# A change to a kernel

A Trainium2 kernel in raw Bass. Each change is traced through the code before it is run; then its result is given, and at the end why.

## The inputs

From the reference program:

~~~python
D_MODEL = 1024
BATCH = 1
SEQ = 256
DEPTH = 2
D_MIX = D_MODEL
HEAD_DIM = 64
RET_HEADS = 4
RET_WIDTH = RET_HEADS * HEAD_DIM
RET_CHUNK = 128
ROPE_BASE = 10000.0
NSA_HEADS = 8
NSA_KV_HEADS = 2
NSA_GROUP = NSA_HEADS // NSA_KV_HEADS
NSA_WIDTH = NSA_HEADS * HEAD_DIM
NSA_KV_WIDTH = NSA_KV_HEADS * HEAD_DIM
CMP_LEN = 32
CMP_STRIDE = 16
SEL_LEN = 64
N_SELECT = 16
WINDOW = 512
NSA_QBLOCK = 64
N_BRANCH = 3
FORCE_SCORE = 1.0e4
LRU_WIDTH = D_MIX - RET_WIDTH - NSA_WIDTH
LRU_BLOCKS = 4
LRU_BLOCK_DIM = LRU_WIDTH // LRU_BLOCKS
CONV_WIDTH = 4
LRU_C = 8.0
DEEPNORM_ALPHA = (2.0 * DEPTH) ** 0.25
DEEPNORM_BETA = (8.0 * DEPTH) ** -0.25
LN_EPS = 1e-5
IN_SIZES = (RET_WIDTH,) * 4 + (NSA_WIDTH,) + (NSA_KV_WIDTH,) * 6 + (NSA_WIDTH, NSA_HEADS * N_BRANCH, LRU_WIDTH, LRU_WIDTH)
D_IN = sum(IN_SIZES)
IN_SPLIT_POINTS = tuple(int(v) for v in np.cumsum(IN_SIZES)[:-1])
DEPTH_2 = 1
GRID_W = 64
CTX_LEN = 256
EPS = 1e-6
MLSTM_HEADS = 4
MLSTM_DH = 128
MLSTM_CHUNK = 128
def setup_inputs(seed=0):
    out = dict(first_inputs(seed))
    for name, value in second_inputs(seed + 1).items():
        if name != "x":
            out[name + "_2"] = value
    return out
def setup_inputs(seed=0):
    import zlib
    import numpy as np
    out = dict(_drawn_inputs(seed))
    spreads = {}
    factors = {'lru_b_a': 8.0,
     'lru_b_x': 8.0,
     'norm_mix_g_2': 3.138,
     'mlstm_norm_g_2': 16.994,
     'attn_q_norm_g_2': 8.0,
     'attn_k_norm_g_2': 8.0,
     'attn_sink_2': 8.0,
     'norm_ffn_g_2': 4.5}
    for name, (base, spread) in spreads.items():
        noise = np.random.default_rng([zlib.crc32(name.encode()), seed]).standard_normal(out[name].shape)
        drawn = base * np.exp(spread * noise) if base else spread * noise
        out[name] = __import__('jax').numpy.asarray(drawn.astype(out[name].dtype))
    for name, factor in factors.items():
        out[name] = (out[name] * factor).astype(out[name].dtype)
    return out
~~~

## The kernel

This version passes the check below. Parts that the changes do not touch are left out, as marked.

~~~python
import concourse.bass as bass
from concourse import mybir
from contextlib import ExitStack
import numpy as np
F32 = mybir.dt.float32
I32 = mybir.dt.int32
U32 = mybir.dt.uint32
ALU = mybir.AluOpType
ACT = mybir.ActivationFunctionType
AX = mybir.AxisListType
P = 128
D = 1024
KC = D // P
S = 256
# ... lines 15 to 32 left out
NBANK = 6
NACC = 2
EH = 8
TOPK = 16
NKEY = 128
# ... lines 38 to 83 left out
    half = HD // 2
# ... lines 85 to 97 left out
    full = np.full((P, P), NEG)
# ... lines 99 to 102 left out
        at = C_MM + (d * TT + t) * 512
# ... lines 104 to 116 left out
def every(ap, n, axis=1):
    dims = [list(d) for d in ap.ap]
    dims.insert(axis, [0, n])
    return bass.AP(ap.tensor, ap.offset, dims)
def program(nc, a, out):
# ... lines 122 to 125 left out
    def sem(name):
        if name not in sems:
            sems[name] = ctx.enter_context(nc.semaphore(name))
        return sems[name]
    def sb(name, width, dt=F32):
        return ctx.enter_context(nc.sbuf_tensor(name, [P, width], dt))
    with ctx:
# ... lines 133 to 138 left out
        arena = sb("arena", ARENA)
# ... lines 140 to 145 left out
        def take(n, at=None):
# ... lines 147 to 162 left out
        chunks += [("br", 0, 0), ("br", 0, 1), ("wo2", 0, 0), ("pq", 0, 1), ("pq", 0, 2)]
        place = {c: (n % NW, n // NW) for n, c in enumerate(chunks)}
        IN_CONST, IN_ARENA = NW, NW + 1
        place[("wo2", 0, 1)] = (IN_CONST, 0)
        place[("pq", 0, 0)] = (IN_ARENA, 0)
        place[("pq", 0, 3)] = (IN_ARENA, 1)
        IN_GATED, GATED = NW + 2, 256 + 16
        place[("w2", 0, 2)] = (IN_GATED, 0)
        loads = chunks[:-2] + [("wo2", 0, 1), ("pq", 0, 0), ("pq", 0, 1), ("pq", 0, 2), ("pq", 0, 3)]
        loads.insert(loads.index(("wo", 1, 0)), ("w2", 0, 2))
        psum = [ctx.enter_context(nc.psum_tensor(f"bank{b}", [P, 512], F32)) for b in range(NBANK + NACC)]
        bank_full = [sem(f"bank_full{b}") for b in range(NBANK + NACC)]
        bank_free = [sem(f"bank_free{b}") for b in range(NBANK + NACC)]
# ... lines 176 to 178 left out
        xT = hT[:, :, S:2 * S]
# ... lines 180 to 254 left out
        h2 = take(TT * D).rearrange("p (t d) -> p t d", t=TT)
        pqT = take(16 * S).rearrange("p (l s) -> p l s", l=16)
        score = take(TT * 16 * NKEY).rearrange("p (t l n) -> p t l n", t=TT, l=16)
        cand = take(TOPK * TOPK)
        hot, hot_b = rt_b[:, 0:TOPK * TOPK], rt_b[:, TOPK * TOPK:2 * TOPK * TOPK]
        work, work_a, work_b = rt_a[:, 0:TOPK * TOPK], rt_a[:, 2 * NKEY:3 * NKEY], rt_a[:, 3 * NKEY:4 * NKEY]
        scaled = take(512)
        tops = take(2 * TOPK)
        topi = take(2 * TOPK).bitcast(U32)
        topf = take(2 * TOPK)
# ... lines 265 to 272 left out
        idx = take(2 * TOPK).bitcast(I32)
# ... lines 274 to 281 left out
        pair = ([arena[:, r * 2 * D:(r + 1) * 2 * D] for r in range(3)] + [take(2 * D) for _ in range(3)]
# ... lines 283 to 285 left out
                + [pqT.rearrange("p l s -> p (l s)")[:, 0:2 * D]]
                + [const[:, C_TRIL + 2 * D:C_TRIL + 4 * D]]
                + [score[:, 1].rearrange("p l n -> p (l n)")])
# ... lines 289 to 296 left out
        def values_nth(at):
            return sum(1 for n in range(APART, at + 1) if slot_of[n] == slot_of[at])
        def slots_in(chunk):
            p = place[chunk][0]
            return {IN_CONST: [6, 16], IN_ARENA: [1, 2]}.get(p, [7 + 2 * p, 8 + 2 * p])
        LAST_EARLY = 17
        freed_by = {n: ("wo2", 1, 1) for n in [5] + slots_in(("wo2", 0, 1))}
# ... lines 304 to 310 stand in the diff
            fresh += new_slots.get(n, [])
            if n == 70:
                last_score = last_user.pop(LAST_EARLY)
            if fresh:
                r = fresh.pop(0)
            else:
                r = min(last_user, key=last_user.get)
            slot_of.append(r)
            use_no.append(sum(1 for q in slot_of[:-1] if q == r))
            last_user[r] = n
        sub = hT[:, :, 0:S].rearrange("p k (j n) -> p k j n", j=2)
        pieces = {}
        plan = [(row, ("q", 1, n, 0)) for n, row in enumerate((1, 3, 5, 7))] + [(9, ("ps", 0, 1)), (11, ("pT", 1))]
# ... lines 324 to 328 left out
        plan += [(83, ("h2", 1, 0)), (85, ("ps", 1, 0)), (87, ("ps", 1, 1))]
# ... lines 330 to 346 left out
        sums = take_small(TT * 24).rearrange("p (t h b) -> p t h b", t=TT, h=8)
# ... lines 348 to 384 left out
        jobs = {}
# ... lines 386 to 390 left out
        def full(eng, name):
            j = jobs[name]
            eng.wait_ge(bank_full[j.bank], j.nth + 1)
            return psum[j.bank]
        def free(ins, name):
            ins.then_inc(bank_free[jobs[name].bank], 1)
        def taken(eng, name):
            j = jobs[name]
            eng.wait_ge(bank_free[j.bank], j.nth + 1)
# ... lines 400 to 428 left out
        def _(pe):
            def job(name, kind="rot"):
                n = count[kind]
                count[kind] += 1
                bank, nth = (n % NBANK, n // NBANK) if kind == "rot" else (NBANK + n % NACC, n // NACC)
                jobs[name] = Done(bank, nth)
                if nth:
                    pe.wait_ge(bank_free[bank], nth)
                return psum[bank]
            def finish(ins, name):
                ins.then_inc(bank_full[jobs[name].bank], 1)
            def weights(chunk):
                s = place[chunk][0]
                pe.wait_ge(w_full[s], 16 * arrival(chunk))
                return slot(chunk)
            def w_used(chunk, name):
                chunk_last[chunk] = name
            def project(name, lhs, w, cols):
                bank = job(name)
# ... lines 448 to 450 left out
                finish(ins, name)
            def project_t(bank, at, w, col, rhs, n_tok):
                for k in range(KC):
                    ins = pe.matmul(bank[:, at:at + n_tok], w[:, k, col:col + P], rhs[:, k, :],
                                    start=(k == 0), stop=(k == KC - 1))
                return ins
# ... lines 457 to 755 left out
            def attn_scores(p):
                t, r = rounds[p]
                for g in range(2):
                    half = slice(g * HD, (g + 1) * HD)
                    bank = job(("as", 2 * p + g))
                    finish(pe.matmul(bank[:, :], aqT[half, r, t * P:(t + 1) * P], akT[half, :], start=True, stop=True),
# ... lines 762 to 782 left out
            bank = job(("fc",))
# ... lines 784 to 787 left out
            finish(ins, ("fc",))
            taken(pe, ("aqT", 1))
            def attn_values(p):
                t, r = rounds[p]
                if r == 0:
                    job(("ao", t), "acc")
                bank = psum[jobs[("ao", t)].bank]
                for g in range(2):
                    taken(pe, ("aT_", 2 * p + g))
                for s in range(4):
                    for g in range(2):
                        half = slice(g * HD, (g + 1) * HD)
                        ins = pe.matmul(bank[half, r * P:(r + 1) * P], akv[:, s, P + g * HD:P + (g + 1) * HD],
                                        softT[:, p % 2, g * 512 + s * P:g * 512 + (s + 1) * P], start=(s == 0), stop=(s == 3))
                if r == 3:
                    finish(ins, ("ao", t))
            def branch_gate(n):
                c, q = n // 4, n % 4
                w = weights(("w2", 0, 6 + c)).rearrange("p (k c) -> p k c", k=KC)
                finish(project_t(job(("gate", n)), 0, w, q * P, hlT, S), ("gate", n))
                if n % 4 == 3:
                    w_used(("w2", 0, 6 + c), ("gate", n))
            def branch(name, src, half, t):
                wb = weights(("br", 0, half)).rearrange("p (k c) -> p k c", k=KC)
                k0 = 0 if name == "bm" else 4
                bank = job((name, half, t))
# ... lines 814 to 817 left out
                finish(ins, (name, half, t))
            def mlstm_scores(h):
                for t in range(TT):
                    bank = job(("qk", h, t))
                    finish(pe.matmul(bank[:, :], mqT[:, h, t * P:(t + 1) * P], mkT[:, h, :], start=True, stop=True),
# ... lines 823 to 845 left out
            def between(n):
                if n < 4:
                    branch_gate(12 + n)
                elif n < 8:
# ... lines 850 to 856 left out
            def mlstm_values(i):
                h, t = mitems[i]
                if h == 0:
                    job(("mo", t), "acc")
                bank = psum[jobs[("mo", t)].bank]
# ... lines 862 to 865 left out
                if h == MH - 1:
                    finish(ins, ("mo", t))
# ... lines 868 to 879 left out
            def out_rows(half, t):
                w = weights(("wo2", 0, half)).rearrange("p (k c) -> p k c", k=KC)
                bank = job(("wo2", half, t))
# ... lines 883 to 886 left out
                finish(ins, ("wo2", half, t))
                if t:
                    w_used(("wo2", 0, half), ("wo2", half, t))
            def key_scores(t, j):
                bank = job(("ps", t, j))
                for b in range(4):
                    l = 4 * j + b
                    ins = pe.matmul(bank[:, b * P:(b + 1) * P], pqT[:, l, t * P:(t + 1) * P], sub[:, l // 2, l % 2, :],
                                    start=True, stop=True)
                finish(ins, ("ps", t, j))
            def head_scores(h):
                taken(pe, ("pq0", h))
                bank = job(("ps0", h))
# ... lines 900 to 905 stand in the diff
            def head_queries(h):
# ... lines 907 to 921 stand in the diff
                for half in range(2):
                    transposes(("h2", t, half), [xT[:, 4 * half + j, t * P:(t + 1) * P] for j in range(4)])
            def queries(c, b, t):
                if (c, b, t) == (0, 0, 1):
                    for half in range(2):
                        taken(pe, ("pT", 1, half))
                w = weights(("pq", 0, c)).rearrange("p (k c) -> p k c", k=KC)
                finish(project_t(job(("pq", c, b, t)), 0, w, b * P, xT[:, :, t * P:(t + 1) * P], P), ("pq", c, b, t))
                if t and b == 3:
                    w_used(("pq", 0, c), ("pq", c, b, t))
            def key_scores_of(t, c):
                for b in range(4):
                    taken(pe, ("pq", c, b, t))
                key_scores(t, c)
            branch("ba", aT, 1, 1)
            latent_transposes(0)
            taken(pe, ("mT", 0))
            branch("bm", mT, 0, 0)
            branch("bm", mT, 1, 0)
            latent_transposes(1)
            out_rows(0, 0)
# ... lines 943 to 955 stand in the diff
            head_queries(1)
            head_scores(1)
            for t in range(TT):
                sums_of = [job(("pv", t, half), "rot" if t else "acc") for half in range(2)]
                for n in range(EH * TOPK):
                    at = t * EH * TOPK + n
                    pe.wait_ge(sem("diag_ready"), at + 1)
                    if at >= APART:
                        pe.wait_ge(sem(f"values_full{slot_of[at]}"), 16 * values_nth(at))
                    for half in range(2):
                        ins = pe.matmul(sums_of[half][:, :], diag[:, at % NDIAG, :], v_row[slot_of[at]][:, half * 512:(half + 1) * 512],
                                        start=(n == 0), stop=(n == EH * TOPK - 1), skip_group_check=True)
                        if n == EH * TOPK - 1 and half == 0:
                            finish(ins, ("pv", t, 0))
                    ins.then_inc(sem("row_used"), 1)
                    if at + 1 == ROWS or group_of[at + 1] != group_of[at]:
                        for piece in filler(group_of[at]):
                            if piece[0] == "q":
                                queries(*piece[1:])
                            elif piece[0] == "h2":
                                rows_back(1)
                            elif piece[0] == "pT":
                                modulated_transposes(1)
# ... lines 979 to 981 left out
        def _(sp):
            x_at = w_at = 0
            for n, (x_to, w_to) in enumerate(FIRST):
                if x_to > x_at:
                    sp.dma_start(xT[:, x_at:x_to, :], a["xT"][:, x_at:x_to, :]).then_inc(sem(f"in_xT{n}"), 16)
                w_part = slice(w_at * 512, w_to * 512)
                sp.dma_start(slot(("w1", 0, 1))[:, w_part], a["w1"][0, 1][:, w_part]).then_inc(sem(f"w_first{n}"), 16)
                x_at, w_at = x_to, w_to
            for chunk in loads:
                s, nth = place[chunk]
                if chunk == ("wo2", 0, 1):
                    sp.wait_ge(sem("mlstm_mu"), MH)
                elif chunk == ("w2", 0, 2):
                    sp.wait_ge(sem("y_lru"), DEPTH)
                elif chunk == ("pq", 0, 0):
                    full(sp, ("mo", 1))
                elif chunk == ("pq", 0, 3):
                    full(sp, chunk_last[("pq", 0, 0)])
                elif nth:
# ... lines 1001 to 1007 left out
                if chunk == ("w1", 0, 1):
                    continue
                src = {"cmp": lambda: a["cmp"][L], "w1": lambda: a["w1b"][L] if c == 4 else a["w1"][L, c if c < 4 else c - 1],
# ... lines 1011 to 1013 left out
                       "br": lambda: a["br"][c], "wo2": lambda: a["wo2"][c], "pq": lambda: a["pq"][c]}[kind]()
# ... lines 1015 to 1033 left out
                if chunk == ("pq", 0, 0):
                    sp.dma_start(hT[:, :, 0:S], a["sk"].rearrange("p (k c) -> p k c", k=KC)).then_inc(sem("in_sk"), 16)
# ... lines 1036 to 1056 left out
            for t in range(TT):
                for half in range(2):
                    c = slice(half * 512, (half + 1) * 512)
# ... lines 1060 to 1063 left out
        def _(act):
# ... lines 1065 to 1068 left out
            def copy(dst, src, scale=1.0):
                return act.activation(dst, src, ACT.Copy, scale=scale)
            def values_and_gates(tt):
                bank = full(act, ("akv", tt))
                copy(akv[:, tt, :], bank[:, 0:256])
                free(copy(gate_tok[:, tt, :], bank[:, 256:GATED]), ("akv", tt))
            def modulated(name, t, half, shift, j, at):
                bank = full(act, (name, t, half))
                for b in range(4):
                    k = 4 * half + b
                    ins = act.activation(hT[:, k, at + t * P:at + (t + 1) * P], bank[:, b * P:(b + 1) * P], ACT.Identity,
                                         scale=modT[:, shift + 1, k, j:j + 1], bias=modT[:, shift, k, j:j + 1])
                    if name == "pT" and t == 0 and b < 3:
                        ins.then_inc(sem(f"pT_columns{half}"), 1)
                free(ins, (name, t, half))
            def context(n):
                if n < 4:
                    bank = full(act, ("mkc", n))
                    free(copy(mkT[:, n, 0:S], bank[:, 0:S], K_SCALE), ("mkc", n))
                elif n < 8:
                    tt, half = divmod(n - 4, 2)
                    bank = full(act, ("mvc", n))
                    free(copy(mv[:, tt, half * S:(half + 1) * S], bank[:, 0:S]), ("mvc", n))
# ... lines 1092 to 1096 left out
            for L in range(DEPTH):
                for t, half in ((0, 0), (0, 1), (1, 0)) if L else ():
                    bank = full(act, ("xT", L, t, half))
                    free(copy(xT[:, 4 * half:4 * half + 4, t * P:(t + 1) * P], bank[:, :].rearrange("p (j s) -> p j s", j=4)),
# ... lines 1101 to 1190 left out
                for p in range(len(rounds)):
                    n = 2 * (rounds[p][0] + 1) * P
                    for g in range(2 if L == 0 else 1):
                        bank = full(act, ("nT", L, 2 * p + g))
                        free(copy(of_pair(probsT, p, g), bank[:, 0:n]), ("nT", L, 2 * p + g))
# ... lines 1196 to 1207 left out
                    if p in (4, 7):
                        t = rounds[p][1] // 3
                        bank = full(act, ("yT", L, t))
                        free(copy(yT[:, 0:2, t * P:(t + 1) * P],
                                  bank[:, 0:2 * P].rearrange("p (j s) -> p j s", j=2)), ("yT", L, t))
            for t in range(TT):
                act.wait_ge(sem("x_next"), TT * (DEPTH - 1) + t + 1)
                act.activation(hl[:, t, :], x3[:, t, :], ACT.Square, accum_out=sumsq[:, 2 + t:3 + t]).then_inc(sem("rms_sq"), 1)
                if t == 0:
                    for half in range(2):
                        modulated("hl", 0, half, 0, 0, S)
            for t in range(TT):
                if t:
                    modulated("hl", 1, 0, 0, 0, S)
# ... lines 1222 to 1226 left out
            for j in range(2):
                bank = full(act, ("mkl", j))
                free(copy(mkT[:, 2 * j:2 * j + 2, S:2 * S], bank[:, :].rearrange("p (b s) -> p b s", b=2), K_SCALE), ("mkl", j))
# ... lines 1230 to 1235 left out
            def latent_values(tt):
                bank = full(act, ("mv", tt))
                free(copy(mv[:, tt, :], bank[:, :]), ("mv", tt))
# ... lines 1239 to 1249 left out
            def mlstm_queries(j):
                bank = full(act, ("mq", j))
                free(copy(mqT[:, 2 * j:2 * j + 2, :], bank[:, :].rearrange("p (b s) -> p b s", b=2)), ("mq", j))
            def query_columns(t):
                bank = full(act, ("aqT", t))
                free(copy(aqT[:, :, t * P:(t + 1) * P], bank[:, :].rearrange("p (j s) -> p j s", j=4)), ("aqT", t))
            def attn_columns(p):
                bank = full(act, ("aT_", 2 * p))
                free(copy(softT[:, p % 2, 0:512], bank[:, :]), ("aT_", 2 * p))
            latent_values(2)
            bank = full(act, ("akT",))
            free(copy(akT, bank[:, :]), ("akT",))
# ... lines 1262 to 1270 left out
            free(copy(fcol.rearrange("p d t c -> p (d t c)"), bank[:, 0:2 * TT * 8]), ("fc",))
# ... lines 1272 to 1289 left out
            for h in range(MH):
                for t in range(TT):
                    i = TT * h + t
                    bank = full(act, ("mT_", i))
                    free(copy(probs2T[:, i % 2, :], bank[:, :]), ("mT_", i))
                    if i == 0:
                        bank = full(act, ("ao", 1))
                        free(copy(aT[:, :, P:2 * P], bank[:, :].rearrange("p (r s) -> p r s", r=4)), ("ao", 1))
# ... lines 1298 to 1305 left out
            def latent(t):
                bank = full(act, ("mT", t))
                free(copy(mT[:, :, t * P:(t + 1) * P], bank[:, :].rearrange("p (j s) -> p j s", j=4)), ("mT", t))
            def x1_squares(t):
                act.wait_ge(sem("x1"), t + 1)
                act.activation(h2[:, t, :], x3[:, t, :], ACT.Square, accum_out=sumsq[:, t:t + 1]).then_inc(sem("rms_sq"), 1)
            def key_scores(t, j):
                bank = full(act, ("ps", t, j))
                free(copy(score[:, t, 4 * j:4 * j + 4, :], bank[:, :].rearrange("p (b n) -> p b n", b=4)), ("ps", t, j))
                taken(act, ("ps", t, j))
                act.sem_inc(sem("scores"), 1)
            def choice_exp(head):
                act.wait_ge(sem("top_sub"), head + 1)
                s, e = (head % 2) * TOPK, (head % 2) * 4
                act.activation(bexp[:, s:s + TOPK], best[:, s:s + TOPK], ACT.Exp, bias=esum[:, e:e + 1],
                               accum_out=esum[:, e + 1:e + 2]).then_inc(sem("top_exp"), 1)
            def rows_back(t):
                for half in range(2):
                    bank = full(act, ("h2", t, half))
                    free(copy(h2[:, t, half * 512:(half + 1) * 512], bank[:, :]), ("h2", t, half))
            def queries(c, b, t):
                bank = full(act, ("pq", c, b, t))
                free(copy(pqT[:, 4 * c + b, t * P:(t + 1) * P], bank[:, 0:P]), ("pq", c, b, t))
            def head_queries(h):
                bank = full(act, ("pq0", h))
                free(copy(pqT[:, 2 * h:2 * h + 2, 0:P], bank[:, 0:2 * P].rearrange("p (b s) -> p b s", b=2)), ("pq0", h))
            def head_scores(h):
                bank = full(act, ("ps0", h))
                free(copy(score[:, 0, 2 * h:2 * h + 2, :], bank[:, 0:2 * P].rearrange("p (b n) -> p b n", b=2)), ("ps0", h))
                taken(act, ("ps0", h))
                act.sem_inc(sem("scores"), 1)
            latent(0)
# ... lines 1338 to 1345 stand in the diff
                two = slice((g % 2) * GROUP, (g % 2) * GROUP + size)
                at = starts[g]
                col = at % (2 * TOPK)
                act.wait_ge(sem("dots"), at + size)
                act.activation(g_sq[:, two], dots[:, col:col + size], ACT.Square, scale=GELU_SQ).then_inc(sem("gelu_sq"), 1)
                act.wait_ge(sem("gelu_in"), g + 1)
                act.activation(g_tanh[:, two], g_in[:, two], ACT.Tanh).then_inc(sem("gelu_tanh"), 1)
                act.wait_ge(sem("w_ready"), g + 1)
# ... lines 1354 to 1358 left out
                if g == 0:
                    head_queries(1)
                    head_scores(1)
                    x1_squares(1)
                for piece in filler(g - 1) if g else []:
                    if piece[0] == "q":
                        queries(*piece[1:])
                    elif piece[0] == "h2":
                        rows_back(1)
                    elif piece[0] == "pT":
                        for half in range(2):
                            modulated("pT", 1, half, 3, 0, S)
# ... lines 1371 to 1378 left out
        def _(dve):
# ... lines 1380 to 1384 left out
            def tt(o, p, q, op):
                return dve.tensor_tensor(o, p, q, op)
# ... lines 1387 to 1390 left out
            def stt(o, p, s, q, op0, op1):
                return dve.scalar_tensor_tensor(o, p, s, q, op0, op1)
            def inverse_root(cols):
                dve.sem_inc(sem("var_ready"), 1)
# ... lines 1395 to 1398 left out
            def log1p_half(e, s, s2, yv):
# ... lines 1400 to 1404 left out
                for c in reversed(ATANH[:-1]):
                    link(stt(yv, yv, c, s2, ALU.add, ALU.mult))
                link(stt(yv, yv, 1.0, s, ALU.add, ALU.mult))
            link(dve.memset(lru_x[:, :, 0:3], 0.0), "lru_pad")
            def preamble():
# ... lines 1410 to 1420 left out
                link(stt(lam_a, lam_f, 2.0, lam_a, ALU.mult, ALU.add))
# ... lines 1422 to 1437 left out
            def add_bias(m0, m1):
                bias = par[:, V_ADA + m0 * KC:V_ADA + m1 * KC]
                v = modT[:, m0:m1, :, :].rearrange("p m k j -> p (m k) j")
                if m0 < 2:
                    link(stt(v, v, 0.5, every(bias, 2, 2), ALU.mult, ALU.add), "ada_bias")
                else:
                    link(stt(v[:, :, 0], v[:, :, 0], 0.5, bias, ALU.mult, ALU.add), "ada_bias")
            def gain(m, at, name):
                n = 2 if m < 2 else 1
                link(stt(modT[:, m, :, 0:n], modT[:, m, :, 0:n], 1.0, every(par[:, at:at + KC], n, 2), ALU.add, ALU.mult), name)
            def modulated(name, t, half, shift, j, at):
                bank = full(dve, (name, t, half))
                for b in range(4):
                    k = 4 * half + b
                    ins = ts(hT[:, k, at + t * P:at + (t + 1) * P], bank[:, b * P:(b + 1) * P], modT[:, shift + 1, k, j:j + 1], ALU.mult,
                             modT[:, shift, k, j:j + 1], ALU.add)
                    if name == "pT" and t == 0 and b < 3:
                        ins.then_inc(sem(f"pT_columns{half}"), 1)
                free(ins, (name, t, half))
            def rope(dst, src, n, cos, sin, name):
# ... lines 1458 to 1460 left out
                tt(v1, src, every(cos, n), ALU.mult)
                swapped = src.rearrange("p n (a d) -> p n a d", a=2)[:, :, ::-1, :]
                ins = tt(v2, swapped, every(sin.rearrange("p (a d) -> p a d", a=2), n), ALU.mult)
                name[0](ins)
                link(tt(dst, v1, t2[:, 0:n * HD].rearrange("p (n d) -> p n d", n=n), ALU.add), name[1])
            def rms_begin(ss, squares):
                dve.wait_ge(sem("rms_sq"), squares)
                link(ts(var[:, 0:1], ss, 1.0 / D, ALU.mult, EPS_RMS, ALU.add))
                dve.sem_inc(sem("var_ready"), 1)
            def rms_end(dst, t):
                root_back()
                link(ts(dst[:, t, :], x3[:, t, :], rstd[:, 0:1], ALU.mult), "h_rows")
            def rms_rows(dst, t, ss, squares):
                rms_begin(ss, squares)
                rms_end(dst, t)
            for L in range(DEPTH):
                rope_tmp = (tmp_a, tmp_b)
                if L:
                    bank = full(dve, ("xT", L, 1, 1))
                    free(dve.tensor_copy(xT[:, 4:8, P:2 * P], bank[:, :].rearrange("p (j s) -> p j s", j=4)), ("xT", L, 1, 1))
# ... lines 1481 to 1576 left out
                def centre(t):
# ... lines 1578 to 1587 left out
                    dve.sem_inc(sem("var_ready"), 1)
# ... lines 1589 to 1594 left out
                def layer_norm(t):
# ... lines 1596 to 1600 left out
                    dve.sem_inc(sem("var_ready"), 1)
# ... lines 1602 to 1734 left out
            def attn_max(p):
                t, r = rounds[p]
                for g in range(2):
                    h = 4 * g + r
                    bank = full(dve, ("as", 2 * p + g))
                    edge, m = (slice(3 * P, 4 * P), C_TRIL) if t == 0 else (slice(2 * P, 3 * P), C_TRIU)
# ... lines 1741 to 1745 left out
            def attn_scale(p):
# ... lines 1747 to 1754 left out
                link(tt(both, both, every(es[:, e:e + 2], 512, 2), ALU.mult), "attn_scaled")
# ... lines 1756 to 1758 left out
            def row_maxima(h):
# ... lines 1760 to 1771 left out
                link(stt(flo_in.rearrange("p (d t) -> p d t", d=2), ft, -1.0, negmu.rearrange("p (d t) -> p d t", d=2),
# ... lines 1773 to 1799 left out
            def latent(t):
# ... lines 1801 to 1807 left out
                free(tt(rt_a.rearrange("p (h d) -> p h d", h=MH), bank[:, :].rearrange("p (h d) -> p h d", h=MH),
                        every(rstd[:, 0:4], MD, 2), ALU.mult), ("mo", t))
                taken(dve, ("mo", t))
                link(stt(m_lat[:, t, :], rt_a, 0.5, mo_t[:, t, :], ALU.mult, ALU.mult), "m_lat")
            def output_gate(t):
                taken(dve, ("mog", t))
                dve.wait_ge(sem("in_norm_g"), 16)
                link(stt(mo_t[:, t, :], mo_t[:, t, :], 1.0, norm_g, ALU.add, ALU.mult))
            def in_blocks(ap):
                return ap.rearrange("p (q s) -> p q s", q=4)
            def branch_a(n):
# ... lines 1819 to 1821 left out
                free(stt(mrgT[:, 4 * half:4 * half + 4, t * P:(t + 1) * P], g, 1.0, in_blocks(bank[:, :]),
                         ALU.add, ALU.mult), ("ba", half, t))
            for h in range(MH):
# ... lines 1825 to 1834 left out
                link(stt(mabs, mden, -1.0, mden, ALU.mult, ALU.max))
                link(tt(mabs, mabs, flo_e_of[h % 2], ALU.max))
                link(dve.reciprocal(mrec, mabs))
                for t in range(TT):
# ... lines 1839 to 1842 left out
                    link(stt(split(probs2[:, i % 2, :]), w[TT + t], mrec[:, TT + t:TT + t + 1], split(probs2[:, i % 2, :]),
# ... lines 1844 to 1859 left out
            def merge_gate(half, t):
                bank = full(dve, ("bm", half, t))
                g = gates_t[:, 8 * half:8 * half + 4, t * P:(t + 1) * P]
                free(stt(in_blocks(rt_b), g, 1.0, in_blocks(bank[:, :]), ALU.add, ALU.mult), ("bm", half, t))
            def merge_add(half, t):
                merged = mrgT[:, 4 * half:4 * half + 4, t * P:(t + 1) * P]
                taken(dve, ("bm", half, t))
                link(tt(merged, merged, in_blocks(rt_b), ALU.add), "mrg")
            def merge(half, t):
                merge_gate(half, t)
                merge_add(half, t)
            def out_rows(half, t):
                c = slice(half * 512, (half + 1) * 512)
                if (half, t) == (0, 0):
                    dve.wait_ge(sem("gates_in"), 32)
                bank = full(dve, ("wo2", half, t))
                gated = scaled if t else rt_a
                free(stt(gated, bank[:, :], 0.5, gate_mix[:, c], ALU.mult, ALU.mult), ("wo2", half, t))
                taken(dve, ("wo2", half, t))
                link(tt(x3[:, t, c], x3[:, t, c], gated, ALU.add), "x1" if half else "dve_step")
            merge(0, 0)
            merge(1, 0)
# ... lines 1882 to 1892 stand in the diff
            def settle():
                dve.wait_ge(sem("choose_step"), counts["choose"])
            def choose(head, part):
                s, e = head % 2, (head % 2) * 4
                t, h = divmod(head, EH)
                top = best[:, s * TOPK:(s + 1) * TOPK]
                first, second = score[:, t, 2 * h, :], score[:, t, 2 * h + 1, :]
                a8, a16 = slice(0, 8), slice(8, TOPK)
                b8, b16 = slice(TOPK, TOPK + 8), slice(TOPK + 8, 2 * TOPK)
# ... lines 1902 to 1908 stand in the diff
                elif part == 1:
                    step(dve.max_index(topi[:, a8], tops[:, a8], first))
                    step(dve.match_replace(work_a, tops[:, a8], first, -3e38))
                elif part == 2:
                    step(dve.max_index(topi[:, b8], tops[:, b8], second))
                    step(dve.match_replace(work_b, tops[:, b8], second, -3e38))
                elif part == 3:
                    step(dve.max(tops[:, a16], work_a))
                    step(dve.max(tops[:, b16], work_b))
                elif part == 4:
                    step(dve.max_index(topi[:, a16], tops[:, a16], work_a))
                    step(dve.max_index(topi[:, b16], tops[:, b16], work_b))
                elif part == 5:
                    step(tt(cand.rearrange("p (a b) -> p a b", a=TOPK), every(tops[:, 0:TOPK], TOPK, 2),
                            every(tops[:, TOPK:2 * TOPK], TOPK), ALU.add))
                    step(dve.tensor_copy(topf, topi))
                elif part == 6:
                    step(dve.max(top[:, a8], cand))
                elif part == 7:
                    step(dve.max_index(bpos[:, a8], top[:, a8], cand))
                    step(dve.match_replace(work, top[:, a8], cand, -3e38))
                    ts(esum[:, e:e + 1], top[:, 0:1], -1.0, ALU.mult).then_inc(sem("top_neg"), 1)
                elif part == 8:
                    step(dve.max(top[:, a16], work))
                elif part == 9:
                    step(dve.max_index(bpos[:, a16], top[:, a16], work))
                    dve.wait_ge(sem("top_neg"), head + 1)
                    dve.sem_inc(sem("top_sub"), 1)
                elif part == 10:
                    step(ts(bhl[:, 0:TOPK], bpos, 4, ALU.logical_shift_right))
                    step(ts(bhl[:, TOPK:2 * TOPK], bpos, TOPK - 1, ALU.bitwise_and))
                elif part == 11:
                    step(dve.tensor_copy(fhl, bhl))
                elif part == 12:
                    iota = const[:, C_IOTA:C_IOTA + TOPK]
                    step(tt(hot.rearrange("p (k a) -> p k a", k=TOPK), every(fhl[:, 0:TOPK], TOPK, 2), every(iota, TOPK), ALU.is_equal))
                    step(tt(hot_b.rearrange("p (k a) -> p k a", k=TOPK), every(fhl[:, TOPK:2 * TOPK], TOPK, 2), every(iota, TOPK), ALU.is_equal))
                elif part == 13:
                    step(tt(hot.rearrange("p (k a) -> p k a", k=TOPK), hot.rearrange("p (k a) -> p k a", k=TOPK), every(topf[:, 0:TOPK], TOPK), ALU.mult))
                    step(tt(hot_b.rearrange("p (k a) -> p k a", k=TOPK), hot_b.rearrange("p (k a) -> p k a", k=TOPK),
                            every(topf[:, TOPK:2 * TOPK], TOPK), ALU.mult))
                elif part == 14:
                    step(dve.tensor_reduce(sel1, hot.rearrange("p (k a) -> p k a", k=TOPK), AX.X, ALU.add))
                    step(dve.tensor_reduce(sel2, hot_b.rearrange("p (k a) -> p k a", k=TOPK), AX.X, ALU.add))
                else:
# ... lines 1954 to 1979 stand in the diff
                hots = [b[:, lo * side:(lo + n) * side].rearrange("p (k a) -> p k a", k=n) for b in (hot, hot_b)]
                iota = const[:, C_IOTA:C_IOTA + side]
                settle()
                step(ts(bhl[:, k], bpos[:, k], 4 if side == TOPK else 3, ALU.logical_shift_right))
                step(ts(bhl[:, TOPK + lo:TOPK + lo + n], bpos[:, k], side - 1, ALU.bitwise_and))
                settle()
                step(dve.tensor_copy(pair_of(fhl), pair_of(bhl)))
                settle()
                for j in range(2):
                    step(tt(hots[j], every(fhl[:, j * TOPK + lo:j * TOPK + lo + n], side, 2), every(iota, n), ALU.is_equal))
                settle()
                for j in range(2):
                    step(tt(hots[j], hots[j], every(topf[:, j * TOPK:j * TOPK + side], n), ALU.mult))
                settle()
# ... lines 1994 to 1999 stand in the diff
                dve.wait_ge(sem("top_exp"), head + 1)
                step(dve.reciprocal(esum[:, e + 2:e + 3], esum[:, e + 1:e + 2]))
                settle()
                step(ts(gate_of[:, s:s + TOPK], bexp[:, s:s + TOPK], esum[:, e + 2:e + 3], ALU.mult, 0.5, ALU.mult))
            def weigh(head):
                t, s = head // EH, head % 2
                if head == EH:
                    for half in range(2):
                        taken(dve, ("h2", 1, half))
                due = []
                for r in range(TOPK):
                    at = head * TOPK + r
# ... lines 2012 to 2014 left out
                    dve.tensor_tensor_reduce(out=u_row[slot_r], in0=u_row[slot_r], in1=h2[:, t, :], scale=1.0, scalar=0.0, op0=ALU.mult,
                                             op1=ALU.add, accum_out=dots[:, s * TOPK + r:s * TOPK + r + 1]).then_inc(sem("dots"), 1)
                    if r == 12 and head == EH:
# ... lines 2018 to 2020 left out
                    if at == 6:
                        rms_end(h2, 1)
                    due += choice_at.get(at, [])
                    if at + 1 < ROWS and group_of[at + 1] == g:
# ... lines 2025 to 2028 left out
                        continue
                    size = sizes[g]
                    two = slice((g % 2) * GROUP, (g % 2) * GROUP + size)
                    four = slice((g % 4) * GROUP, (g % 4) * GROUP + size)
                    these = slice(s * TOPK + r + 1 - size, s * TOPK + r + 1)
# ... lines 2034 to 2036 left out
                    stt(g_in[:, two], g_sq[:, two], GELU_C, dots[:, these], ALU.add, ALU.mult).then_inc(sem("gelu_in"), 1)
# ... lines 2038 to 2041 left out
                    stt(wcur[:, four], g_tanh[:, two], 1.0, g_dot[:, two], ALU.add, ALU.mult).then_inc(sem("w_ready"), 1)
                    if at == 1:
                        out_rows(1, 1)
                if head + 1 < TT * EH:
                    choice_weights(head + 1)
            def result(t):
                for half in range(2):
                    c = slice(half * 512, (half + 1) * 512)
                    if half == 0:
                        full(dve, ("pv", t, 0))
                    else:
                        dve.wait_ge(sem("row_used"), (t + 1) * EH * TOPK)
                    bank = psum[jobs[("pv", t, half)].bank]
                    free(tt(scaled, bank[:, :], gate_ffn[:, c], ALU.mult), ("pv", t, half))
# ... lines 2056 to 2061 stand in the diff
            step(dve.match_replace(work, best[:, 0:8], cand, -3e38))
            ts(esum[:, 0:1], best[:, 0:1], -1.0, ALU.mult).then_inc(sem("top_neg"), 1)
            for part in (8, 9):
                choose(0, part)
            decode(TOPK // 2, "idx_ready")
            out_rows(0, 1)
            choice_weights(0)
            for half in range(2):
                taken(dve, ("h2", 0, half))
            for head in range(TT * EH):
                weigh(head)
            result(1)
        @block.gpsimd
        def _(pool):
# ... lines 2076 to 2087 left out
            pool.dma_start(hT[:, :, 0:S], a["ctxT"]).then_inc(sem("in_ctxT"), 16)
            pool.wait_ge(sem("ctx_root_out"), 16)
            pool.dma_start(ctx_root, ctx_scratch.to_broadcast([P, S])).then_inc(sem("ctx_root"), 16)
            for cols in (4, 4, 1, 1):
                root(cols)
            for cols in (1, 1, 8, 8, 8, 4, 4, 1):
                root(cols)
            for head in range(TT * EH):
# ... lines 2096 to 2104 stand in the diff
                    if at == 11:
# ... lines 2106 to 2111 stand in the diff
                    if at < APART:
                        pool.indirect_dma_start(out=pair[here], out_offset=None, in_=a["peer_uv"],
                                                in_offset=bass.IndirectOffsetOnAxis(ap=idx[:, s:s + 1], axis=0)
                                                ).then_inc(sem(f"row_full{here}"), 16)
                        continue
                    pool.indirect_dma_start(out=u_row[here], out_offset=None, in_=a["peer_uv"],
                                            in_offset=bass.IndirectOffsetOnAxis(ap=idx[:, s:s + 1], axis=0)
                                            ).then_inc(sem(f"row_full{here}"), 16)
                    for n in ([at - LEAD] if at < ROWS - 1 else range(at - LEAD, ROWS)):
                        if n >= APART:
                            s = n % (2 * TOPK)
                            pool.indirect_dma_start(out=v_row[slot_of[n]], out_offset=None, in_=a["peer_uv"],
                                                    in_offset=bass.IndirectOffsetOnAxis(ap=idx[:, s:s + 1], axis=0),
# ... lines 2125 to 2128 left out
def layout(i):
    f = {k: np.asarray(v) for k, v in i.items()}
    at = np.cumsum([0, 256, 256, 256, 256, 512, 128, 128, 128, 128, 128, 128, 512, 24, 256, 256])
# ... lines 2132 to 2137 left out
    a["xT"] = np.ascontiguousarray(a["x"].T.reshape(KC, P, S).transpose(1, 0, 2))
# ... lines 2139 to 2145 left out
    for l in range(DEPTH):
        c = V_LRU + l * 16
        for b in range(2):
            r = slice(b * P, (b + 1) * P)
# ... lines 2150 to 2172 left out
    at = np.cumsum([0, 512, 512, 512, 512, 16, 512, 128, 128, 1024, 1024])
# ... lines 2174 to 2182 left out
    a["wo2"] = pack(f["w_out_2"][0], 2)
    a["pq"] = pack(f["peer_w_query_2"][0], 4)
    a["sk"] = np.ascontiguousarray(f["peer_sub_keys_2"][0].transpose(3, 0, 1, 2)).reshape(P, 16 * NKEY)
# ... lines 2186 to 2197 left out
~~~

## The check

Each version is built for the chip and then run in the instruction-level simulator with its race detector on. The run must end, and the outputs must be finite and agree with the reference within bounds. A version can fail by a data race, a semaphore race, a deadlock, NaN or inf, wrong values, a read of memory that it has not written, or a refusal by the build. The simulator fills memory that was never written with NaN and refuses most reads of bytes that still belong to an earlier tile.

## Change 1, to the kernel above

~~~diff
--- before.py
+++ after.py
@@ -304,7 +304,9 @@
         freed_by.update({n: ("wo2", 0, 1) for n in slots_in(("wo2", 0, 0))})
         freed_by.update({n: ("pq", c, 3, 1) for c in (1, 2, 3) for n in slots_in(("pq", 0, c))})
         freed_by.update({n: ("ps", 1, 3) for n in (13, 14, 15)})
-        new_slots = {0: [0, 17, 3, 4] + slots_in(("wo2", 0, 0)) + [5] + slots_in(("wo2", 0, 1)),
+        freed_by[0] = ("bm", 1, 1)
+        GATES_SLOT = 3
+        new_slots = {0: [17, 4, 0, 3] + slots_in(("wo2", 0, 0)) + [5] + slots_in(("wo2", 0, 1)),
                      78: slots_in(("pq", 0, 1)), 95: slots_in(("pq", 0, 2)), 112: slots_in(("pq", 0, 3)), 122: [13, 14, 15]}
         slot_of, use_no, last_user, fresh = [], [], {}, []
         for n in range(ROWS):
@@ -900,6 +902,23 @@
                 for b in range(2):
                     ins = pe.matmul(bank[:, b * P:(b + 1) * P], pqT[:, 2 * h + b, 0:P], sub[:, h, b, :], start=True, stop=True)
                 finish(ins, ("ps0", h))
+            def first_head():
+                w = weights(("pq", 0, 0)).rearrange("p (k c) -> p k c", k=KC)
+                bank = job(("pq0", 0, 0))
+                for n in range(KC):
+                    half, k = n % 2, 4 * (n % 2) + n // 2
+                    if n // 2 < 3:
+                        pe.wait_ge(sem(f"pT_columns{half}"), n // 2 + 1)
+                    else:
+                        taken(pe, ("pT", 0, half))
+                    ins = pe.matmul(bank[:, 0:P], w[:, k, 0:P], xT[:, k, 0:P], start=(n == 0), stop=(n == KC - 1))
+                finish(ins, ("pq0", 0, 0))
+                finish(project_t(job(("pq0", 0, 1)), 0, w, P, xT[:, :, 0:P], P), ("pq0", 0, 1))
+                pe.wait_ge(sem("in_sk"), 16)
+                for b in range(2):
+                    taken(pe, ("pq0", 0, b))
+                    bank = job(("ps0", 0, b))
+                    finish(pe.matmul(bank[:, 0:P], pqT[:, b, 0:P], sub[:, 0, b, :], start=True, stop=True), ("ps0", 0, b))
             def modulated_transposes(t):
                 pe.wait_ge(sem("h_rows"), 3 + t)
                 row_blocks("pT", h2, t)
@@ -907,15 +926,6 @@
                 w = weights(("pq", 0, 0)).rearrange("p (k c) -> p k c", k=KC)
                 bank = job(("pq0", h))
                 for b in range(2):
-                    if h == 0 and b == 0:
-                        for n in range(KC):
-                            half, k = n % 2, 4 * (n % 2) + n // 2
-                            if n // 2 < 3:
-                                pe.wait_ge(sem(f"pT_columns{half}"), n // 2 + 1)
-                            else:
-                                taken(pe, ("pT", 0, half))
-                            pe.matmul(bank[:, 0:P], w[:, k, 0:P], xT[:, k, 0:P], start=(n == 0), stop=(n == KC - 1))
-                        continue
                     ins = project_t(bank, b * P, w, (2 * h + b) * P, xT[:, :, 0:P], P)
                 finish(ins, ("pq0", h))
             def rows_back(t):
@@ -943,13 +953,11 @@
             out_rows(1, 0)
             taken(pe, ("mT", 1))
             branch("bm", mT, 0, 1)
+            modulated_transposes(0)
+            first_head()
             branch("bm", mT, 1, 1)
             for half in range(2):
                 w_used(("br", 0, half), ("bm", half, 1))
-            modulated_transposes(0)
-            head_queries(0)
-            pe.wait_ge(sem("in_sk"), 16)
-            head_scores(0)
             rows_back(0)
             out_rows(0, 1)
             out_rows(1, 1)
@@ -1338,8 +1346,9 @@
             latent(1)
             x1_squares(0)
             modulated("pT", 0, 0, 3, 0, S)
-            head_queries(0)
-            head_scores(0)
+            for b in range(2):
+                bank = full(act, ("pq0", 0, b))
+                free(copy(pqT[:, b, 0:P], bank[:, 0:P]), ("pq0", 0, b))
             rows_back(0)
             choice_exp(0)
             for g, size in enumerate(sizes):
@@ -1882,11 +1891,9 @@
             out_rows(0, 0)
             out_rows(1, 0)
             rms_begin(sumsq[:, 0:1], 5)
+            rms_end(h2, 0)
+            modulated("pT", 0, 1, 3, 0, S)
             merge(0, 1)
-            rms_end(h2, 0)
-            merge_gate(1, 1)
-            modulated("pT", 0, 1, 3, 0, S)
-            merge_add(1, 1)
             def step(ins):
                 ins.then_inc(sem("choose_step"), 1)
                 counts["choose"] = counts.get("choose", 0) + 1
@@ -1902,7 +1909,7 @@
                 if part:
                     settle()
                 else:
-                    dve.wait_ge(sem("scores"), h + 1 if head < 2 else head // 2 + 2)
+                    dve.wait_ge(sem("scores"), 1 if head == 1 else head // 2 + 1)
                 if part == 0:
                     step(dve.max(tops[:, a8], first))
                     step(dve.max(tops[:, b8], second))
@@ -1954,26 +1961,30 @@
                     stt(idx[:, s * TOPK:(s + 1) * TOPK], sel1, float(NKEY), sel2, ALU.mult, ALU.add).then_inc(sem("idx_ready"), 1)
             def first_eight():
                 n = TOPK // 2
-                first, second = score[:, 0, 0, :], score[:, 0, 1, :]
+                first, second = full(dve, ("ps0", 0, 0))[:, 0:P], psum[jobs[("ps0", 0, 1)].bank][:, 0:P]
                 a8, b8 = slice(0, n), slice(TOPK, TOPK + n)
                 sums = cand[:, 0:n * n]
                 pair_of = lambda buf: buf.rearrange("p (a k) -> p a k", a=2)[:, :, 0:n]
-                dve.wait_ge(sem("scores"), 1)
                 step(dve.max(tops[:, a8], first))
+                full(dve, ("ps0", 0, 1))
                 step(dve.max(tops[:, b8], second))
                 settle()
-                step(tt(sums.rearrange("p (a b) -> p a b", a=n), every(tops[:, a8], n, 2), every(tops[:, b8], n), ALU.add))
                 step(dve.max_index(topi[:, a8], tops[:, a8], first))
                 step(dve.max_index(topi[:, b8], tops[:, b8], second))
+                step(tt(sums.rearrange("p (a b) -> p a b", a=n), every(tops[:, a8], n, 2), every(tops[:, b8], n), ALU.add))
                 settle()
+                step(dve.tensor_copy(pair_of(topf), pair_of(topi)))
                 step(dve.max(best[:, 0:n], sums))
-                step(dve.tensor_copy(pair_of(topf), pair_of(topi)))
                 settle()
+                stt(idx[:, 0:1], topf[:, 0:1], float(NKEY), topf[:, TOPK:TOPK + 1], ALU.mult, ALU.add).then_inc(sem("idx_best"), 1)
                 step(dve.max_index(bpos[:, 0:n], best[:, 0:n], sums))
-                decode(0, "idx_first", n)
+                decode(0, "idx_first", n, 1)
                 step(dve.match_replace(work_a, tops[:, a8], first, -3e38))
                 step(dve.match_replace(work_b, tops[:, b8], second, -3e38))
-            def decode(lo, done, side=TOPK):
+                settle()
+                for b in range(2):
+                    dve.sem_inc(bank_free[jobs[("ps0", 0, b)].bank], 1)
+            def decode(lo, done, side=TOPK, known=0):
                 n = TOPK // 2
                 k = slice(lo, lo + n)
                 pair_of = lambda buf: buf.rearrange("p (a k) -> p a k", a=2)[:, :, k]
@@ -1994,6 +2005,7 @@
                 for j, sel in enumerate((sel1, sel2)):
                     step(dve.tensor_reduce(sel[:, k], hots[j], AX.X, ALU.add))
                 settle()
+                k = slice(lo + known, lo + n)
                 stt(idx[:, k], sel1[:, k], float(NKEY), sel2[:, k], ALU.mult, ALU.add).then_inc(sem(done), 1)
             def choice_weights(head):
                 s, e = (head % 2) * TOPK, (head % 2) * 4
@@ -2056,6 +2068,7 @@
                     taken(dve, ("pv", t, half))
                     link(tt(x3[:, t, c], x3[:, t, c], scaled, ALU.add), "result")
             first_eight()
+            merge(1, 1)
             for part in (3, 4, 5):
                 choose(0, part)
             settle()
@@ -2096,9 +2109,11 @@
                 if head:
                     pool.wait_ge(sem("idx_ready"), head + 1)
                 else:
-                    pool.wait_ge(sem("idx_first"), 1)
+                    pool.wait_ge(sem("idx_best"), 1)
                 for r in range(TOPK):
                     at = head * TOPK + r
+                    if at == 1:
+                        pool.wait_ge(sem("idx_first"), 1)
                     if at == TOPK // 2:
                         pool.wait_ge(sem("idx_ready"), 1)
                     here = slot_of[at]
@@ -2106,6 +2121,8 @@
                         root(1)
                     if use_no[at]:
                         pool.wait_ge(sem("row_used"), max(n for n in range(at) if slot_of[n] == here) + 1)
+                    elif here == GATES_SLOT:
+                        taken(pool, ("bm", 1, 1))
                     elif here in freed_by:
                         full(pool, freed_by[here])
                     s = (head % 2) * TOPK + r
~~~

### Trace

1. Hunks in order.
 - Slot tables: `freed_by[0] = ("bm", 1, 1)`, `GATES_SLOT = 3`, first slots 17, 4, 0, 3 instead of 0, 17, 3, 4.
 - PE: new `first_head` with banks `("pq0",0,b)` and `("ps0",0,b)`.
 - PE: the h == 0 branch leaves `head_queries`.
 - PE: `modulated_transposes(0)` and `first_head()` go ahead of `branch("bm", mT, 1, 1)`.
 - ACT: two pqT copies replace `head_queries(0)` and `head_scores(0)`.
 - DVE: `rms_end` and `modulated("pT",0,1)` precede `merge(0,1)`; `merge(1,1)` moves after `first_eight()`.
 - DVE: `scores` thresholds; `first_eight` reads PSUM and writes `idx[:,0:1]` with `idx_best`; `decode` gains `known`.
 - Pool: waits on `idx_best`, then `idx_first` at row 1; slot 3 waits for `taken(bm,1,1)`.

2. Rotating banks. Let `bm(0,1)` be job N. Then pT halves are N+1 and N+2, `pq0,0,0` N+3, `pq0,0,1` N+4, `ps0,0,0` N+5, `ps0,0,1` N+6, `bm(1,1)` N+7, `h2` N+8 and N+9, `wo2(0,1)` N+10, `wo2(1,1)` N+11, `pq0,1` N+12, `ps0,1` N+13. With six banks, N+6 shares the bank of `bm(0,1)`. Can that wait for ever? DVE frees it in `merge(0,1)`, which stands before `first_eight`, and PE issued `bm(0,1)` before the transposes. It closes. N+3 to N+5 reuse banks of mT and the two wo2 jobs of t = 0, if the latent transposes take one bank each; all are consumed earlier on ACT and DVE.

3. Next wrap. N+7 needs pT half 0, freed by ACT. N+8 needs pT half 1, freed by DVE before `merge(0,1)`. N+9 and N+10 need the pq0 copies by ACT. N+11 and N+12 need the ps0 banks, freed by `dve.sem_inc(bank_free[...], 1)` at the end of `first_eight`. N+13 needs `bm(1,1)`, freed in `merge(1,1)`. Each job has exactly one free: ACT no longer frees head 0's scores, so the counts stay one per job.

4. Is that manual free early? `sem_inc` may be sequencer work that does not wait for the engine. The line before it is `settle()`, a wait for all `choose_step` increments, and both `match_replace` reads of PSUM are in `step(...)`. The increment follows their completion.

5. Cycle between DVE and PE. DVE's first blocking read is `full(dve, ("ps0",0,0))`. PE reaches it after pT columns (ACT half 0, DVE half 1), pqT copies and `in_sk`. ACT runs `modulated("pT",0,0)`, then both pq0 copies, with no DVE score work between. PE then issues `bm(1,1)`, whose bank is free, and DVE's `merge(1,1)` consumes it. PE's `out_rows(0,1)` needs merged columns; `mrg` increments still come in order (0,0), (1,0), (0,1), (1,1). No cycle. The roots on Pool keep their order: no new `rms_begin` or root is added.

6. `first_head` arithmetic. Eight k steps in order 0,4,1,5,2,6,3,7: n//2 = 0,1,2 wait for `pT_columns` 1,2,3, and n = 6,7 wait for `taken`. That matches the three increments per half plus `free`. start at n = 0, stop at n = 7. The second projection uses column P, the old (2h+b)*P with b = 1. Each group now owns a bank, so no `first_mm` clears another's bits. Score matmuls read `pqT[:, b, 0:P]` after `taken(pe, ("pq0",0,b))`.

7. PSUM operands. `max`, `max_index` and `match_replace` take one tensor from PSUM each; the Trainium skill's PSUM page allows VectorE one PSUM tensor input and reads of fp32. `tops` is in SBUF. While DVE reads `ps0,0,0`, PE may write `ps0,0,1` or `bm(1,1)`, in other banks, so the bank collision rule is respected. The second `max` follows `full(dve, ("ps0",0,1))`.

8. Does anything still read `score[:,0,0:2]`, now unwritten? For head 0 only parts 3, 4, 5, 8, 9 are called, and these read tops, topi, work_a, work_b, work and best. `first` and `second` are only views there. `key_scores` covers later j. It closes.

9. `scores` counts. `head_scores(1)` gives 1, then seven key_scores give 2 to 8. Head 1 waits 1; heads 2 and 3 wait 2; heads 8 and 9 wait 5; heads 14 and 15 wait 8. Old waits were one greater with one more increment. Exact.

10. `first_eight` data flow on DVE. A same-engine read after write needs a semaphore by the vector page. max, settle; max_index and sums, settle; topf copy and best max, settle; `stt idx[:,0:1]` reads topf after that settle. bpos is settled by decode's first `settle()`. Is entry 0 the right expert? best[0] is the maximum of pairwise sums of descending lists, hence position 0, giving topf[0]*128 + topf[16]. `max_index` would give position 0 as well. decode then writes idx 1 to 7 (`lo + known` = 1), and the second decode 8 to 15. sel1 and sel2 are still reduced on eight columns. No double write of idx[0].

11. Pool: row 0 waits `idx_best`, row 1 `idx_first`, row 8 `idx_ready`. Each semaphore has its own increment, and no count is shared.

12. rt_a and rt_b. hot and hot_b alias rt_b. `merge(1,1)` writes rt_b after decode's reductions were settled. `merge_add` waits `taken` and reads it before the second decode writes hot, in queue order after several settles. work_a and work_b alias rt_a, which `merge` does not touch, and `choose(0,3)` settles before reading them. Both live ranges are disjoint.

13. Rows now land earlier. Slot 0 is `arena[:, 0:2D]`; row 2 waits for `bm(1,1)` full, so PE's last mT reads are done. Slot 3 at row 3 waits for `bm(1,1)` freed, after `merge_gate` read gates_t. Could slot 17 (`score[:,1]`) or slot 4, or the early writes of pqT, tops and cand, overlap gates_t half 1 or mT? The placements in lines 180 to 254 are left out. The guards name one slot for mT and one for the gates; no printed line shows another overlap. Slot 5 and the weight slots keep their later guards, so mrgT is protected.

14. Slot rotation. Nine initial slots, so 17 serves rows 0, 9, ..., 63, and `last_user.pop(17)` at n = 70 returns 63 instead of 64. Waits use `slot_of` and the computed last user, so DVE, PE and Pool follow the new map. Row 9 waits row_used 1, row 10 waits 2; `root(1)` comes at row 11 ahead of that row's wait. The DVE `rms_end(h2,1)` at row 6 is still fed: `wo2(1,1)`, which gates rows 6 to 8, is issued without it.

15. Weighing. Counts, banks, waits and values agree. The riskiest new access is the early gather into reused memory: slots 0 and 3 are closed by `full(pool, freed_by[here])` and `taken(pool, ("bm", 1, 1))`, while slots 4 and 17 rest on hidden placement. The next riskiest, PSUM held by DVE, is closed by the `settle()` before the frees. The forecast is a pass, with a race from hidden aliasing as the remaining risk.

Verdict before the run: it passes the check (chance of passing: 80 in 100).

### Result

The version passed the check. It also gave the right result on a Trainium2 chip.

## Why change 1 passed

A near version failed with a data race:

~~~text
RaceCondition: Single-core race (core 0)
WRITE(arena) without proper synchronization with prior op READ(arena) which is PE instruction #1959, but this WRITE is only synchronized with PE instructions through #1946. The current op is SDMA packets on SWDGE queue 0 (qPoolDynamic) engines 0,1,2,3,4,5,6,7,8,9,10,11,12,13,14,15 (#3 on engine 0).
Prior Instruction I-2596 :  PE Matmult out=[dt.float32@bank5_set+384:[[512, 128], [1, 128]]] in=[dt.float32@arena_set+128:[[28540, 128], [1, 128]], dt.float32@wring_set+8576:[[12288, 128], [1, 128]]] start_tensor_calc=True stop_tensor_calc=False tile_size=(128, 128) tile_position=(0, 0) 
[cut]
~~~

From that version to this one:

~~~diff
--- before.py
+++ after.py
@@ -305,5 +305,7 @@
         freed_by.update({n: ("pq", c, 3, 1) for c in (1, 2, 3) for n in slots_in(("pq", 0, c))})
         freed_by.update({n: ("ps", 1, 3) for n in (13, 14, 15)})
-        new_slots = {0: [0, 17, 3, 4] + slots_in(("wo2", 0, 0)) + [5] + slots_in(("wo2", 0, 1)),
+        freed_by[0] = ("bm", 1, 1)
+        GATES_SLOT = 3
+        new_slots = {0: [17, 4, 0, 3] + slots_in(("wo2", 0, 0)) + [5] + slots_in(("wo2", 0, 1)),
                      78: slots_in(("pq", 0, 1)), 95: slots_in(("pq", 0, 2)), 112: slots_in(("pq", 0, 3)), 122: [13, 14, 15]}
         slot_of, use_no, last_user, fresh = [], [], {}, []
@@ -2120,4 +2122,6 @@
                     if use_no[at]:
                         pool.wait_ge(sem("row_used"), max(n for n in range(at) if slot_of[n] == here) + 1)
+                    elif here == GATES_SLOT:
+                        taken(pool, ("bm", 1, 1))
                     elif here in freed_by:
                         full(pool, freed_by[here])
~~~

The change lets gathers begin before `branch("bm", mT, 1, 1)` is consumed. In the kernel before the change, row 0 waited for `idx_first`. DVE produced that after `merge_gate(1, 1)`, so mT and gates_t had already been read. Now row 0 waits only for `idx_best`, and `merge(1, 1)` runs after `first_eight()`.

The near version gave rows 0 to 3 the slots 0, 17, 3, 4 with no guard on 0 or 3. Slot 0 is `arena[:, 0:2 * D]`. The message sets a SWDGE write to arena against PE #1959, a matmul reading `arena_set+128`, width 128, into bank5 at +384. Those are likely the columns `mT[:, 0, P:2 * P]` in the last block of bm(1, 1); the names are inferred, since mT's placement is left out. PE was ordered only through #1946.

The passing version puts slots 17 and 4 first, and `full(pool, freed_by[0])` with `("bm", 1, 1)` holds row 2 until that job's last matmul. `taken(pool, ("bm", 1, 1))` holds row 3 until `merge_gate` has read gates_t; a version lacking only this guard was not run. The deciding rule comes from the message and the code: a gather into memory that another engine last read needs a wait that covers that last reader. An index semaphore serves only if its producer follows that reader.

The trace in hindsight. The forecast was right. Step 13 decided it: slot 0 waits for bm(1, 1) full and slot 3 for it freed.

Step 5 says "DVE's first blocking read is `full(dve, ("ps0",0,0))`". In the changed stretch `modulated("pT", 0, 1, 3, 0, S)` and `merge(0, 1)` wait on banks earlier. PE issues their jobs before `first_head()`, so the absence of a cycle stands.

The bank wrap in steps 2 and 3, the `scores` thresholds 1, 2, 5 and 8, and row 63 as slot 17's last early use all recount correctly. Steps 2 and 13 rested on left-out lines: one bank per latent transpose, and what slots 4 and 17 overlap. The pass shows no race on those slots in this run.

To carry over. When a gather is released by an earlier index semaphore, list for each first-used slot the last reader of the memory under it, and check that a wait still covers that reader once the old, later semaphore no longer does.
